# A change to a kernel

A Trainium2 kernel in Tile. Each change is traced through the code before it is run; then its result is given, and at the end why.

## The inputs

From the reference program:

~~~python
D_MODEL = 1024
BATCH = 1
SEQ = 1024
DEPTH = 2
CTX_LEN = 256
GRID_W = 64
BLOCK = 128
WINDOW = 128
ROPE_BASE = 10000.0
NORM_EPS = 1e-6
NEG_INF = -1e30
F32 = jnp.float32
MIX_W = D_MODEL
RW_HEAD = 64
RW_W = MIX_W // 4
RW_HEADS = RW_W // RW_HEAD
RW_DECAY_LORA = 32
RW_ICLR_LORA = 32
RW_GATE_LORA = 64
RW_GN_EPS = 64e-5
DF_W = MIX_W // 4
DF_HEADS = 4
DF_V = DF_W // DF_HEADS
DF_QK = DF_V // 2
GQ_W = MIX_W - RW_W - DF_W
GQ_HEAD = 64
GQ_HEADS = GQ_W // GQ_HEAD
GQ_KV = 2
GQ_GROUP = GQ_HEADS // GQ_KV
D_FF = ((8 * D_MODEL // 3 + 127) // 128) * 128
IN_SIZES = (RW_W, RW_W, RW_W, RW_GATE_LORA, 2 * RW_DECAY_LORA, 2 * RW_ICLR_LORA,
            DF_HEADS * 2 * DF_QK, DF_HEADS * 2 * DF_QK, DF_W,
            GQ_HEADS * GQ_HEAD, GQ_KV * GQ_HEAD, GQ_KV * GQ_HEAD)
IN_W = sum(IN_SIZES)
kernel_name = 'hybrid_rwkv7_diffattn_swa_prefix_dit'
_first_inputs = setup_inputs
_narrow_inputs = setup_inputs
~~~

The reference program's inputs, by name, type and shape:

~~~text
x: float32 [1, 1024, 1024]
c: float32 [1, 1024]
ctx: float32 [1, 256, 1024]
c_ctx: float32 [1024]
ada_w: float32 [2, 1024, 6144]
ada_b: float32 [2, 6144]
norm_g: float32 [2, 4, 1024]
w_in: float32 [2, 1024, 2496]
w_out: float32 [2, 1024, 1024]
rw_conv: float32 [2, 3, 768]
rw_w0: float32 [2, 2, 256]
rw_w_up: float32 [2, 2, 32, 256]
rw_a0: float32 [2, 2, 256]
rw_a_up: float32 [2, 2, 32, 256]
rw_g_up: float32 [2, 64, 256]
rw_k_k: float32 [2, 256]
rw_k_a: float32 [2, 256]
rw_r_k: float32 [2, 4, 64]
rw_ln_g: float32 [2, 256]
rw_ln_b: float32 [2, 256]
df_lambda: float32 [2, 4, 32]
df_norm_g: float32 [2, 64]
gq_sink: float32 [2, 8]
ff_w_gate: float32 [2, 1024, 2816]
ff_w_up: float32 [2, 1024, 2816]
ff_w_down: float32 [2, 2816, 1024]
ff_conv_w: float32 [2, 3, 2816]
ff_conv_b: float32 [2, 2816]
~~~

## The kernel

This version passes the check below. Parts that the changes do not touch are left out, as marked.

~~~python
# ... lines 1 to 3 stand in the diff
import concourse.bass as bass
import concourse.tile as tile
from concourse import mybir
from concourse._compat import with_exitstack
F32 = mybir.dt.float32
F32R = mybir.dt.float32r
BF16 = mybir.dt.bfloat16
I32 = mybir.dt.int32
AF = mybir.ActivationFunctionType
# ... lines 13 to 16 left out
D = 1024
T = 1280
NT = 10
NCTX = 2
KD = 8
DFF = 2816
NF = DFF // 128
NEPS = 1e-6
# ... lines 25 to 28 left out
DEPTH = 2
# ... lines 30 to 52 left out
OPX = (1, 3, 5, 7)
# ... lines 54 to 58 left out
BASE = ("hA0", "fB", "x", "xj", "h")
DLD = (1, 1)
OPB = 1, 3, 3
ED = "p"
EX = "v"
EY = "v"
EZ = "p"
ES = "p"
EM = "v"
E1 = "p"
E2 = "v"
E3 = "p"
E4 = "v"
# ... lines 72 to 74 left out
ODB = 1
XB = 2
# ... lines 77 to 79 left out
ADB = 0
# ... lines 81 to 91 left out
UB = 2
# ... lines 93 to 113 left out
    same = (t[:, None] // 64) == (t[None, :] // 64)
# ... lines 115 to 147 left out
class K:
# ... lines 149 to 153 left out
        self.dp = ec(tc.tile_pool(name="dram", bufs=1, space=DRAM))
        self.sp = ec(tc.tile_pool(name="small", bufs=1))
        self.uid = 0
        self.rs = None
# ... lines 158 to 161 left out
    def sbuf(self, name, tags=(), side="left"):
        es = ExitStack()
        p = es.enter_context(self.tc.tile_pool(name=name, bufs=1, reuse_waits="tile", side=side))
        for t in tags:
            self.pools[t] = p
            es.callback(self.pools.pop, t)
        if not tags:
            self.mp = p
        return es
    def psum(self, name, banks, side="left"):
        es = ExitStack()
        self.pp = p = es.enter_context(self.tc.tile_pool(name=name, bufs=1, space=PSUM, reuse_waits="tile", side=side))
        for n, (t, k) in banks.items():
            self.banks[n] = (p, t, k)
            es.callback(self.banks.pop, n, None)
        return es
    def al(self, tag, shape, bufs=1, dt=F32, n=None):
        return self.pools.get(tag, self.mp).tile(shape, dt, tag=tag, bufs=bufs, name=self.nm(n or tag))
    def sm(self, shape, tag, bufs=2, dt=F32):
        return self.sp.tile(shape, dt, tag=tag, bufs=bufs, name=self.nm(tag))
    def bk(self, n):
        pool, tag, bufs = self.banks[n if n in self.banks else None]
        return pool.tile([128, 512], F32, tag=tag, bufs=bufs, name=self.nm(n))
    def dram(self, shape, n):
        return self.dp.tile(shape, F32, name=n, tag=n)
    def load(self, out, in_, q=None):
        (q or self.nc.sync).dma_start(out=out, in_=in_)
    def rsqrt(self, y, ss, scale, eps, n, op1=ALU.add, tag="n"):
        v = self.nc.vector
        p = ss.shape[0]
        h = self.sm([128, 8], (tag if tag in "do" else "n") + "h", RB)[:p, :n]
        it = self.sm([128, 8], (tag if tag in "do" else "n") + "i", RB, I32)[:p, :n]
        t = self.sm([128, 8], (tag if tag in "do" else "n") + "t", RB)[:p, :n]
        v.tensor_scalar(out=t, in0=ss, scalar1=scale, scalar2=eps, op0=ALU.mult, op1=op1)
        v.tensor_scalar(out=it, in0=t.bitcast(I32), scalar1=1, scalar2=None, op0=ALU.arith_shift_right)
        v.tensor_scalar(out=y.bitcast(I32), in0=it, scalar1=-1.0, scalar2=float(0x5F3759DF), op0=ALU.mult, op1=ALU.add)
        v.tensor_scalar(out=h, in0=t, scalar1=-0.5, scalar2=None, op0=ALU.mult)
        for _ in range(3):
            if tag in RSP:
                v = self.nc.gpsimd
            v.tensor_tensor(out=t, in0=y, in1=y, op=ALU.mult)
            v.tensor_tensor(out=t, in0=t, in1=h, op=ALU.mult)
            if tag in RSP:
                v.tensor_scalar(out=t, in0=t, scalar1=1.5, scalar2=None, op0=ALU.add)
                v.tensor_tensor(out=y, in0=t, in1=y, op=ALU.mult)
            else:
                v.scalar_tensor_tensor(out=y, in0=t, scalar=1.5, in1=y, op0=ALU.add, op1=ALU.mult)
    def split(self, hi, lo, src, eh, el):
        nc = self.nc
        if eh == "a":
            nc.scalar.activation(hi, src, AF.Copy)
        elif eh == "v":
            nc.vector.tensor_copy(hi, src)
        else:
            nc.gpsimd.tensor_copy(hi, src)
        e = nc.vector if el == "v" else nc.gpsimd
        e.tensor_tensor(out=lo, in0=src, in1=hi, op=ALU.subtract)
    def mm3(self, out, lh, ll, rh, rl, first, last):
        mm = self.nc.tensor.matmul
        mm(out, lh, rh, start=first, stop=False)
        mm(out, lh, rl, start=False, stop=False)
        mm(out, ll, rh, start=False, stop=last)
# ... lines 224 to 227 left out
        self.scr_mod = [self.dram([2, 6144], f"scr_mod{l}") for l in range(DEPTH)]
# ... lines 229 to 243 left out
        nc.scalar.activation(t, r, AF.Tanh, scale=0.5)
        nc.vector.tensor_scalar(out=t, in0=t, scalar1=1.0, scalar2=0.5, op0=ALU.add, op1=ALU.mult)
        nc.vector.tensor_tensor(out=t, in0=t, in1=r, op=ALU.mult)
        ps = self.bk("c")
# ... lines 248 to 280 left out
        rows = self.al("xj", [128, 128], 1, n="brow")[:24]
        self.load(rows[0:16], a["ada_b"][0, 0:2048].rearrange("(r p) -> r p", p=128))
        self.load(rows[16:24], a["norm_g"][0, 0].rearrange("(r p) -> r p", p=128))
        pt = self.bk("modT")
# ... lines 285 to 287 left out
        pt = self.bk("modT")
# ... lines 289 to 304 left out
        A = self.sm([128, 2, 8], "modA", 2)
# ... lines 306 to 315 left out
        ps = self.bk("modT")
# ... lines 317 to 319 left out
        A = self.sm([128, 2, 8], "modA", 2)
# ... lines 321 to 335 left out
        ps = self.bk("par")
        nc.tensor.transpose(ps[:, :116], r, self.ident[:116, :116])
        self.pt = self.sm([128, 116], "pt", 1)
# ... lines 339 to 399 left out
    def xsrc(self, i, t):
        if i < 0:
            if t < NCTX:
                return self.a["ctx"][0, t * 128:(t + 1) * 128, :]
            return self.a["x"][0, (t - NCTX) * 128:(t - NCTX + 1) * 128, :]
        return self.scr_x[i][t * 128:(t + 1) * 128, :]
# ... lines 406 to 411 left out
        rs = self.sm([128, 4], "nrs", 2)
        xs = []
# ... lines 414 to 427 left out
    def norm_steps(self, src, tiles, A, SH, dst, one=None, hb=HB):
# ... lines 429 to 431 left out
        xs = self.norm_rows(src, tiles)
# ... lines 433 to 443 left out
    GROUPS = (((2, 3, 4), (0, 1)), ((5, 6, 7), (8, 9)))
# ... lines 445 to 449 left out
        tiles = self.GROUPS[g][half]
# ... lines 451 to 499 left out
        ps = self.bk("tm")
# ... lines 501 to 509 left out
        t1 = self.al("ra", [128, 512], 2)
# ... lines 511 to 520 left out
    def parts(self, x, src, n, w, d, scale=1.0):
# ... lines 522 to 545 left out
        last = l == DEPTH - 1
        late = []
        for base, cols in self.ATTN:
# ... lines 549 to 600 left out
        last = l == DEPTH - 1
        hv = (0,) if last and g == 0 else (1, 0)
        W = self.wchunk(l, [(512, 448)])
# ... lines 604 to 606 left out
        W = self.wchunk(l, [(0, 512)])
# ... lines 608 to 615 left out
        pair = []
# ... lines 617 to 627 left out
        A, SH = self.mod
# ... lines 629 to 637 left out
        for _ in self.attn_proj(l, 0, self.W0, done):
# ... lines 639 to 649 left out
        raw = self.al("raw" + x, [128, 3, 258], 1)
# ... lines 651 to 658 left out
        res = []
# ... lines 660 to 672 left out
        return dict(v=[self.al("rv", [128, T], 2) for _ in range(2)], pq=two(), kb=two(), R=None,
                    G=[None] * 20, wa={},
                    wc=self.sm([128, 20, 2, 2], "wc", 1),
                    bon=[self.sm([128, 20], "bonus", 2) for _ in range(2)])
    def rw_prep(self, st, ct, pr, last, x=""):
        nc = self.nc
        v, wc = st["v"][ct], st["wc"]
        vv, gp, act, mm = nc.vector, nc.gpsimd, nc.scalar, nc.tensor.matmul
        pt, ph = self.pt, self.ph
# ... lines 682 to 694 left out
        act.activation(sq, k, AF.Square, scale=kkw)
# ... lines 696 to 698 left out
        rs = self.sm([128, 4], "kkrs", 2)
# ... lines 700 to 704 left out
        vv.tensor_tensor(out=th, in0=pw.rearrange("p (i d c) -> p i d c", i=2, d=2),
                         in1=w0c.unsqueeze(1).broadcast_to([128, 2, 2, 128]), op=ALU.add)
        act.activation(th, th, AF.Tanh, scale=0.5)
        yield
        thh = tmp([128, 2, 2, 128], "thh", F32R)
        act.activation(thh, th, AF.Copy, bias=1.0)
        thl = tmp([128, 2, 2, 128], "thl", F32R)
        vv.scalar_tensor_tensor(out=thl, in0=th, scalar=1.0, in1=thh, op0=ALU.add, op1=ALU.subtract)
        rx = tm1([128, 4, 64], "rx")
        act.activation(rx, rs.unsqueeze(2).broadcast_to([128, 4, 64]), AF.Copy)
        ps = self.bk("kk")
# ... lines 716 to 718 left out
        vv.scalar_tensor_tensor(out=kk, in0=k, scalar=kkw, in1=ps[:, :256], op0=ALU.mult, op1=ALU.mult)
# ... lines 720 to 729 left out
        act.activation(kd, ta, AF.Identity, scale=ph[:, 4 + ct:5 + ct], bias=ph[:, 6 + ct:7 + ct])
        vv.tensor_tensor(out=kd, in0=kd, in1=kb2, op=ALU.mult)
        vv.scalar_tensor_tensor(out=ta, in0=ta, scalar=1.0, in1=kk.unsqueeze(1).broadcast_to([128, 2, 256]),
                                op0=ALU.add, op1=ALU.mult)
# ... lines 734 to 767 left out
        gp.tensor_tensor(out=bs, in0=kd[:, 0], in1=kd[:, 1], op=ALU.add)
        vv.scalar_tensor_tensor(out=bs, in0=bs, scalar=rkw, in1=r, op0=ALU.mult, op1=ALU.mult)
# ... lines 770 to 797 left out
        vv = nc.vector if INV[self.l][b] == "v" else nc.gpsimd
# ... lines 799 to 821 left out
        mm, vv = nc.tensor.matmul, nc.vector
# ... lines 823 to 825 left out
        pair = [self.bk("gram") for _ in range(2)]
# ... lines 827 to 833 left out
        for h, ps in enumerate(pair):
# ... lines 835 to 840 left out
        ps = self.bk("off")
# ... lines 842 to 876 left out
        mm, vv, act = nc.tensor.matmul, nc.vector, nc.scalar
# ... lines 878 to 894 left out
        ys = self.al("ys", [128, 512], 2)
# ... lines 896 to 942 left out
    def rw_readout(self, st, tiles, tag="rt", bufs=6, end=False):
        nc = self.nc
        vv, gp, act, mm = nc.vector, nc.vector if end else nc.gpsimd, nc.scalar, nc.tensor.matmul
# ... lines 946 to 953 left out
        gp.tensor_tensor(out=xm, in0=xm, in1=x1, op=ALU.add)
        x8 = xm.rearrange("p t (a v) -> p (t a) v", v=64)
        bc = lambda ap, n: ap.unsqueeze(2).broadcast_to([128, n, 64])
        vv.tensor_reduce(out=m, in_=x8, axis=AX.X, op=ALU.add)
        vv.tensor_scalar(out=m, in0=m, scalar1=1.0 / 64, scalar2=None, op0=ALU.mult)
        gp.tensor_tensor(out=x8, in0=x8, in1=bc(m, 8), op=ALU.subtract)
        sq = tmp([128, 8, 64], "gsq")
        act.activation(sq, x8, AF.Square)
        vs, rs = self.al("rvs", [128, 8], 2), self.al("rrs", [128, 8], 2)
        vv.tensor_reduce(out=vs, in_=sq, axis=AX.X, op=ALU.add)
        self.rsqrt(rs, vs, 1.0 / 64, GEPS, 8, tag="g")
        yield
        gp.tensor_tensor(out=x8, in0=x8, in1=bc(rs, 8), op=ALU.mult)
# ... lines 967 to 977 left out
        gp.tensor_tensor(out=x8, in0=x8, in1=bv.rearrange("p t a v -> p (t a) v"), op=ALU.add)
# ... lines 979 to 982 left out
        vv.tensor_tensor(out=xm, in0=pg.rearrange("p (t c) -> p t c", t=2), in1=xm, op=ALU.mult)
# ... lines 984 to 993 left out
    def together(*gs):
        gs = list(gs)
        while gs:
            for g in list(gs):
                if next(g, gs) is gs:
                    gs.remove(g)
# ... lines 1000 to 1014 left out
        st = self.st = self.rw_begin()
# ... lines 1016 to 1023 left out
        st = self.st
# ... lines 1025 to 1055 left out
        tg(read((2, 9), end=True))
# ... lines 1057 to 1069 left out
        ps = self.bk(bank)
# ... lines 1071 to 1078 left out
        ps = self.bk(bank)
# ... lines 1080 to 1132 left out
        for _ in range(3):
# ... lines 1134 to 1138 left out
        vv, act, gp, mm = nc.vector, nc.scalar, nc.gpsimd, nc.tensor.matmul
        last = l == DEPTH - 1
# ... lines 1141 to 1258 left out
    def gq_units(self, l, late):
        nc = self.nc
        vv, act, gp, mm = nc.vector, nc.scalar, nc.gpsimd, nc.tensor.matmul
        t1 = 2 if l == DEPTH - 1 else 0
        units = []
        H = [{}, {}]
        for qt, g in ((qt, g) for qt in range(t1, NT) for g in range(2)):
            hs = H[g]
            def head(g=g, hs=hs):
# ... lines 1268 to 1276 left out
                raw = self.al("hA0", [128, NT, 64], 8, n="gvr")
                self.load(raw, self.scr_v[4 + g].rearrange("(t p) d -> p t d", p=128))
                v = [self.al(t, [128, n, 129], b, F32R, "gv") for t, n, b in (("hA0", 5, 8), ("fB", 4, 8), ("gv", 1, 2))]
                for x, r in zip(v, (raw[:, 0:5], raw[:, 5:9], raw[:, 9:10])):
                    gp.memset(x[:, :, 64:65].bitcast(F32), 1.0)
                    self.split(x[:, :, 0:64], x[:, :, 65:129], r, "v", "p")
                hs["v"] = [x[:, i] for x in v for i in range(x.shape[1])]
            us = {}
            kts = [0, 1] + (list(range(max(qt - 1, 2), min(qt + 1, NT - 1) + 1)) if qt >= NCTX else [])
            def scores(g=g, qt=qt, kts=kts, us=us, hs=hs, head=head):
# ... lines 1287 to 1293 stand in the diff
                    self.cast(self.band3, self.a["k_band"])
                src = self.scr_gq[qt, :, 4 * g:4 * g + 4]
                self.cast(q1.rearrange("p (h t) -> p h t", h=4), src)
                self.cast(q2[0:64].rearrange("p (h t) -> p h t", h=4), src[0:64])
                nloc = len(kts) - 2
                m2 = self.al("gmx", [128, 2, 4], 2)
                def prod(o, h, k0, n):
                    hc = slice(h * 128, h * 128 + 128)
# ... lines 1302 to 1366 left out
    def post(self, y, ss, rs, gate, x, out, junk):
        nc = self.nc
        for h in range(2):
            j = self.al(junk, [128, 512], UB if junk == "fu" else 1, BF16)
            nc.scalar.activation(j, y[h], AF.Square, accum_out=ss[:, h:h + 1])
        nc.vector.tensor_tensor(out=ss[:, 2:3], in0=ss[:, 0:1], in1=ss[:, 1:2], op=ALU.add)
        self.rsqrt(rs, ss[:, 2:3], 1.0 / D, NEPS, 1, tag="o")
        for h in range(2):
            c = slice(h * 512, h * 512 + 512)
            t = self.al("cv", [128, 512], 2, n="po")
            nc.vector.scalar_tensor_tensor(out=t, in0=y[h], scalar=rs, in1=gate[:, c], op0=ALU.mult, op1=ALU.mult)
# ... lines 1378 to 1385 stand in the diff
            rt, rb = dict(wl=("wraw", 3), wraw=("xj", 1)).get(t, ("wr", 2))
            r = self.al(rt, [128, 512], rb, n="wr")
            self.load(r, self.a["w_out"][l, k * 128:(k + 1) * 128, h * 512:h * 512 + 512])
            if t == "fraw":
                hi, lo = (self.al(t, [128, 512], 2, F32R, n) for n in ("oh", "ol"))
            else:
                w = self.al(t, [128, 2, 512], bufs[t], F32R, "ow")
# ... lines 1393 to 1396 left out
    def outproj(self, l, src, dst, A2):
        nc = self.nc
        last = l == DEPTH - 1
        W, done = self.W, 0
        blk, todo = self.ffn_first(dst, *A2)
        rest = todo[-1][1]
        self.rs, sums = self.sm([128, NT], "rows", 2), self.sm([128, 2, NT], "rsum", 1)
        def rows(t0, t1):
# ... lines 1405 to 1415 stand in the diff
                    k = 4 * b + i
                    nc.tensor.transpose(ps[:, i * 128:i * 128 + 128], y[:, k * 128:k * 128 + 128], self.ident)
                p3 = ps.rearrange("p (k t) -> p k t", k=4)
                nc.scalar.activation(yh[:, 4 * b:4 * b + 4], p3, AF.Copy)
                nc.vector.tensor_tensor(out=yl[:, 4 * b:4 * b + 4], in0=p3, in1=yh[:, 4 * b:4 * b + 4], op=ALU.subtract)
            return x, yh, yl
        tiles = list(range(NCTX if last else 0, NT))
        nxt = head(tiles[0])
        for t in tiles:
            x, yh, yl = nxt
# ... lines 1426 to 1439 stand in the diff
                for h in range(2):
                    nc.scalar.activation(self.al(junk, [128, 512], UB if junk == "fu" else 1, BF16), x[:, h * 512:h * 512 + 512], AF.Square, accum_out=sums[:, h, t:t + 1])
            ready = [p for p in todo if p[1] <= done]
            if ready:
# ... lines 1444 to 1452 stand in the diff
        def finish():
            end()
            rows(rest, NT)
        return blk, finish
    FFN = (
        ((322, (((0, 1), ((0, 1, 0, 256),)), ((2, 3, 4), ((0, 258, 0, 64), (1, 0, 64, 320)))),
# ... lines 1459 to 1468 stand in the diff
        return {b: [self.al(t, [128, 2, n], 8, F32R, "h" + b) for _ in range(4)]
                for b, t in (("11", "hA0"), ("21", "hA0"), ("22", "fB"), ("T3", "fB"))}
    def ffn_first(self, src, A, SH):
        n, subs, zeros, halo, nb = self.FFN[self.l][0]
        blk = self.ffn_blocks(0)
        for half, z in zeros:
            for b in ("22", "T3") if half else ("11", "21"):
# ... lines 1476 to 1482 stand in the diff
        for t in tiles:
            x = (self.al("x", [128, D], self.xb) if slots is None else self.al(slots, [128, D], 3, n="x"))[:r]
            self.load(x, self.xsrc(src, t)[:r])
            self.nc.vector.tensor_scalar(out=x, in0=x, scalar1=self.rs[:r, t:t + 1], scalar2=None, op0=ALU.mult)
            xs.append(x)
        return xs
    def ffn_part(self, src, tiles, segs, A, SH, blk):
# ... lines 1490 to 1492 left out
        xs = self.ffn_rows(src, tiles, r)
        for kk in range(4):
            low = {}
            for b, k in enumerate((kk, kk + 4)):
                ps = self.bk("hTp")
                for i, x in enumerate(xs):
                    nc.tensor.transpose(ps[:, i * 128:i * 128 + r], x[:, k * 128:k * 128 + 128], self.ident[:r, :r])
# ... lines 1500 to 1506 stand in the diff
                        self.split(o[:, 0, c0:c0 + w], o[:, 1, c0:c0 + w], h, "v", "p")
                    if half == 0:
                        put("21" if b else "11")
                    elif b == 0:
                        low[c0] = h
                    else:
                        put("22")
                        nc.gpsimd.tensor_tensor(out=h, in0=h, in1=low[c0], op=ALU.subtract)
                        put("T3")
            yield
    def ffn_second(self, src, A, SH):
        nc = self.nc
        vv, gp = nc.vector, nc.gpsimd
        n, subs, zeros, halo, _ = self.FFN[self.l][1]
        xs = [self.ffn_rows(src, ts, slots="wraw" if i else None) for i, (ts, _) in enumerate(subs)]
# ... lines 1522 to 1526 left out
        blk = self.ffn_blocks(1)
        for b in ("T1", "T2", "T4"):
            blk[b] = []
        for x, (ts, segs) in zip(xs, subs):
            for kk in range(4):
                for b, k in enumerate((kk, kk + 4)):
# ... lines 1533 to 1535 left out
                    for half, c0, t0, w in segs:
                        nc.scalar.activation(raws[kk][:, half, b, c0:c0 + w], ps[:, t0:t0 + w], AF.Identity,
                                             scale=A[:, 0, k:k + 1], bias=SH[:, 0, k:k + 1])
        for kk, r in enumerate(raws):
# ... lines 1540 to 1554 left out
            for b, x in (("T1", t14[:, :, 0]), ("T2", t2), ("T4", t14[:, :, 1])):
                blk[b].append(x)
        return blk
    def ffn_T(self, blk):
        vv, gp = self.nc.vector, self.nc.gpsimd
        n = self.FFN[self.l][0][0]
        for b in ("T1", "T2", "T4"):
# ... lines 1562 to 1573 stand in the diff
            gp.tensor_tensor(out=r[:, 1], in0=r[:, 1], in1=b21[:, 1], op=ALU.subtract)
            t = self.al("T14", [128, 2, 2, n], 4, F32R)
            self.split(t[:, 0], t[:, 1], r, "a", "v")
            for b, x in (("T1", t[:, :, 0]), ("T2", t2), ("T4", t[:, :, 1])):
                blk[b].append(x)
    PROD = dict(P1=("11", "11"), P2=("12", "21"), P3=("S4", "22"), P4=("22", "T4"), P5=("S1", "T1"), P6=("S2", "T2"), P7=("S3", "T3"))
# ... lines 1580 to 1585 stand in the diff
        last = l == DEPTH - 1
        nm = self.nm
        ft = lambda sh, tag, bufs, dt=F32: self.al(tag, sh, bufs, dt)
        fb = lambda n: self.bk(n)
        lay = self.FFN[l]
        n = lay[0][0]
        W = 2 * n
        m = slice(1, W - 1)
        eng = lambda e: vv if e == "v" else gp
        self.ffn_T(nxt)
        before()
        nrs = None if last else self.sm([128, NT], "rows", 2)
        for g in range(2):
            blk = nxt
            tiles = [(t, p[0][0] * n + p[0][1] + 128 * j) for ts, p in lay[g][1] for j, t in enumerate(ts)]
            ys = []
# ... lines 1602 to 1688 stand in the diff
                t = ft([128, W], "cv", 2)
                gp.tensor_scalar(out=t[:, m], in0=raw[:, m], scalar1=w3[1], scalar2=bb, op0=ALU.mult, op1=ALU.add)
                vv.scalar_tensor_tensor(out=t[:, m], in0=raw[:, 0:W - 2], scalar=w3[0], in1=t[:, m], op0=ALU.mult, op1=ALU.add)
                vv.scalar_tensor_tensor(out=t[:, m], in0=raw[:, 2:W], scalar=w3[2], in1=t[:, m], op0=ALU.mult, op1=ALU.add)
                act.activation(t[:, m], t[:, m], AF.Silu)
                eng(EM).tensor_tensor(out=t[:, m], in0=q[:, m], in1=t[:, m], op=ALU.mult)
                g2 = ft([128, 2, W], "ahl", 3, F32R)
# ... lines 1696 to 1706 left out
            def down(f0, fin=iter(()), side=iter(())):
                for i, (t, c) in enumerate(tiles):
                    for h in range(2):
# ... lines 1710 to 1712 left out
                        hs = slice(h * 512, h * 512 + 512)
# ... lines 1714 to 1798 left out
    def run(self):
        for l in range(DEPTH):
# ... lines 1801 to 1804 left out
            if l == 0:
                base = self.sbuf("base0", BASE)
                in_a = self.sbuf("ina0", ("aw", "ab", "am"))
# ... lines 1808 to 1814 left out
            in_a = self.sbuf(f"inc{l}", ("stg",))
# ... lines 1816 to 1823 left out
            df_p = self.psum(f"pd{l}", {**{n: ("x", XB) for n in (("ds", "op") if ADB else ("ds", "ada", "op"))}, **{n: ("o", ODB) for n in (("od", "yTo", "o") if ODB + XB > 3 else ("od", "yTo"))}}, "right")
# ... lines 1825 to 1833 left out
            ada = self.ada(1, range(8, 24), 4) if last else K.chain(self.ada(0, range(8, 24), 4), self.ada(1, range(8), 4))
            late = []
            units = self.df_units(l, late)
            with self.tc.high_priority(HPO[l]) if HPO[l] else ExitStack():
                K.blend((self.streams(units, late, LEAD[l], AHD[l]), sum(u[2] + u[3] for u in units)),
                        (ada, ADS[l] * (16 if last else 24)))
            for es in (p_m, p_r, mx_b, mx_a, df_s):
# ... lines 1841 to 1850 stand in the diff
            late = []
# ... lines 1852 to 1864 stand in the diff
            ff_t = self.sbuf(f"fft{l}", ("T2", "T14"), "right")
            with self.psum(f"pf{l}", {"m": ("m", 4), "hTp": ("m", 4)}, "right"):
# ... lines 1867 to 1874 stand in the diff
CONSTS = ["k_ident", "k_gmask", "k_tri", "k_cols", "k_band", "k_mask8", "k_rope_df", "k_rope_gq"]
@with_exitstack
def kernel_body(ctx: ExitStack, tc: tile.TileContext, *args):
    names = ARGS + CONSTS
    K(ctx, tc, dict(zip(names, args)), args[-1]).run()
def kernel(**inputs):
    import concourse.bacc as _bacc
    import concourse.tile as _tile
# ... lines 1883 to 1887 left out
    for name in ARGS + CONSTS:
        arr = np.ascontiguousarray(np.asarray(inputs[name] if name in ARGS else hc[name]))
        arrays[f"in_{name}_dram"] = arr
        args.append(nc.dram_tensor(f"in_{name}_dram", arr.shape, _mybir.dt.from_np(arr.dtype), kind="ExternalInput").ap())
    args.append(nc.dram_tensor("out_0_dram", (1, 1024, 1024), F32, kind="ExternalOutput").ap())
# ... lines 1893 to 1896 left out
~~~

## The check

Each version is built for the chip and then run in the instruction-level simulator with its race detector on. The run must end, and the outputs must be finite and agree with the reference within bounds. A version can fail by a data race, a semaphore race, a deadlock, NaN or inf, wrong values, a read of memory that it has not written, or a refusal by the build. The simulator fills memory that was never written with NaN and refuses most reads of bytes that still belong to an earlier tile. Tile gives a tile its slot at its first write; tiles of one tag take their slots in the order in which the code first writes them, while other ready work may be reordered; a deadlock over slots is found when the kernel is built.

## Change 1, to the kernel above

~~~diff
--- before.py
+++ after.py
@@ -1,3 +1,4 @@
+import itertools
 import math
 from contextlib import ExitStack
 import numpy as np
@@ -1287,7 +1288,7 @@
                 if qt == t1:
                     head()
                 KH, KL = hs["K"]
-                q = self.al("x", [128, 2, 512], 3, F32R, "gq")
+                q = self.al(*(("x" if qt % 2 else "fraw", [128, 2, 512], 2) if l == DEPTH - 1 else ("x", [128, 2, 512], 3)), F32R, "gq")
                 q1, q2 = us["q1"], us["q2"] = q[:, 0], q[:, 1]
                 if qt >= NCTX and self.band3 is None:
                     self.band3 = self.al("band3", [128, 384], 1, F32R)
@@ -1378,8 +1379,11 @@
             nc.gpsimd.tensor_tensor(out=x[:, c], in0=x[:, c], in1=t, op=ALU.add)
         self.load(out, x)
     def op_weights(self, l):
-        slots = ["fwh"] * 3 + ["fraw"] + ["dh"] * 2 + ["dl"] * 2 + ["yacc"] * 5 + ["wl"] * 2 + ["wraw"]
-        bufs = dict(fwh=3, fraw=2, wraw=3, dh=2, dl=2, yacc=5, wl=3)
+        if l == DEPTH - 1:
+            slots = ["wo"] * 8 + ["fwh"] * 3 + ["wo"] + ["wl"] * 3 + ["wraw"]
+        else:
+            slots = ["fwh"] * 3 + ["fraw"] + ["dh"] * 2 + ["dl"] * 2 + ["yacc"] * 5 + ["wl"] * 2 + ["wraw"]
+        bufs = dict(fwh=3, fraw=2, wraw=3, dh=2, dl=2, yacc=5, wl=3, wo=9)
         self.W = [[], []]
         for i, t in enumerate(slots):
             h, k = divmod(i, KD)
@@ -1405,11 +1409,11 @@
             nc.vector.tensor_tensor(out=sums[:, 0, t0:t1], in0=sums[:, 0, t0:t1], in1=sums[:, 1, t0:t1], op=ALU.add)
             self.rsqrt(self.rs[:, t0:t1], sums[:, 0, t0:t1], 1.0 / D, NEPS, t1 - t0)
         def head(t):
-            y = self.al("y", [128, D], OPB[1])
+            y = self.al("fraw", [128, D], 2, n="y") if last else self.al("y", [128, D], OPB[1])
             self.load(y, self.scr_y[t * 128:t * 128 + 128, :])
-            x = self.al("ahl", [128, D], 3, n="xr")
+            x = self.al("ahl", [128, D], 2 if last else 3, n="xr")
             self.load(x, self.xsrc(src, t))
-            yh, yl = (self.al("yt", [128, KD, 146], 4, F32R, n)[:, :, :128] for n in ("yh", "yl"))
+            yh, yl = (self.al("yt", [128, KD, 128 if last else 146], 4, F32R, n)[:, :, :128] for n in ("yh", "yl"))
             for b in range(2):
                 ps = self.bk("yTo")
                 for i in range(4):
@@ -1426,14 +1430,13 @@
             if t in (0, NCTX):
                 gate = self.al("dr", [128, D], 1, n="gate")
                 self.load(gate, self.scr_mod[l][1 if t < NCTX else 0, 2048:3072].partition_broadcast(128))
-            o = []
-            for h in range(2):
-                ps = self.bk("op" if t in OPX else "b")
+            o = [None, None]
+            for h in (1, 0) if last and t == NT - 1 else (0, 1):
+                o[h] = ps = self.bk("op" if t in OPX else "b")
                 for k in range(KD):
                     self.mm3(ps, yh[:, k], yl[:, k], W[h][k][0], W[h][k][1], k == 0, k == KD - 1)
                     if h == 0 and k == 3 and t + 1 < NT:
                         nxt = head(t + 1)
-                o.append(ps)
             def end(t=t, o=o, gate=gate, x=x, junk="xj" if t == NT - 1 else "fu"):
                 self.post(o, self.sm([128, 4], "oss", 3), self.sm([128, 1], "ors", 3), gate, x,
                           self.scr_x[dst][t * 128:t * 128 + 128, :], junk)
@@ -1444,9 +1447,11 @@
                 todo.remove(ready[0])
                 rows(*ready[0][:2])
                 self.together(ready[0][2])
-            if t < NT - 1:
+            if last or t < NT - 1:
                 end()
                 done = t + 1
+        if last:
+            return blk, todo, rows
         for t0, t1, p in todo:
             rows(t0, t1)
             self.together(p)
@@ -1459,10 +1464,8 @@
           ((0, 0), (0, 257), (1, 321)), (1, 320), 5),
          (322, (((5, 6, 7), ((0, 2, 0, 320), (1, 0, 320, 64))), ((8, 9), ((1, 64, 0, 256),))),
           ((0, 0), (1, 320), (1, 321)), (0, 1), None)),
-        ((258, (((2, 3), ((0, 2, 0, 256),)), ((4, 5), ((1, 0, 0, 256),))),
-          ((0, 0), (0, 1), (1, 257)), (1, 256), 6),
-         (258, (((6, 7), ((0, 2, 0, 256),)), ((8, 9), ((1, 0, 0, 256),))),
-          ((0, 0), (1, 256), (1, 257)), (0, 1), None)),
+        ((512, (((2, 3), ((0, 0, 0, 256),)), ((4, 5), ((0, 256, 0, 256),)), ((6, 7), ((1, 0, 0, 256),)), ((8, 9), ((1, 256, 0, 256),))),
+          (), None, None),),
     )
     def ffn_blocks(self, g):
         n = self.FFN[self.l][g][0]
@@ -1476,7 +1479,8 @@
                 for t in blk[b]:
                     self.nc.gpsimd.memset(t[:, :, z:z + 1].bitcast(F32), 0.0)
         self.edge = self.sm([128, KD], "edge", 1)
-        subs += ((nb,), ((*halo, 0, 1),)),
+        if halo:
+            subs += ((nb,), ((*halo, 0, 1),)),
         return blk, [(ts[0], ts[-1] + 1, self.ffn_part(src, ts, segs, A, SH, blk)) for ts, segs in subs]
     def ffn_rows(self, src, tiles, r=128, slots=None):
         xs = []
@@ -1500,7 +1504,7 @@
                 for half, c0, t0, w in segs:
                     h = (self.al("xj", [128, 512], 1, n="h12") if half > b else self.al("h", [128, 384], HB))[:, :w]
                     nc.scalar.activation(h, ps[:, t0:t0 + w], AF.Identity, scale=A[:, s, k:k + 1], bias=SH[:, s, k:k + 1])
-                    if tiles[-1] == (4, 5)[self.l] and half and r > 1:
+                    if self.l == 0 and tiles[-1] == 4 and half and r > 1:
                         nc.gpsimd.tensor_copy(self.edge[:, k:k + 1], h[:, w - 1:w])
                     def put(name):
                         o = blk[name][kk]
@@ -1562,12 +1566,12 @@
             blk[b] = []
         for kk in range(4):
             b11, b21, b22, t3 = (blk[b][kk] for b in ("11", "21", "22", "T3"))
-            s = self.al("fraw", [128, 2, n], 2, n="ts")
+            s = self.al(*(("cv", [128, 2, n], 4) if self.l == DEPTH - 1 else ("fraw", [128, 2, n], 2)), n="ts")
             vv.tensor_tensor(out=s, in0=t3, in1=b11, op=ALU.add)
             vv.tensor_tensor(out=s[:, 0], in0=s[:, 0], in1=s[:, 1], op=ALU.add)
             t2 = self.al("T2", [128, 2, n], 4, F32R)
             self.split(t2[:, 0], t2[:, 1], s[:, 0], "a", "p")
-            r = self.al("x", [128, 2, n], 3, n="ts")
+            r = self.al("x", [128, 2, n], self.xb, n="ts")
             vv.tensor_tensor(out=r[:, 0], in0=b22[:, 0], in1=s[:, 0], op=ALU.subtract)
             gp.tensor_tensor(out=r[:, 1], in0=s[:, 0], in1=b21[:, 0], op=ALU.subtract)
             vv.tensor_tensor(out=r[:, 0], in0=r[:, 0], in1=b22[:, 1], op=ALU.add)
@@ -1580,6 +1584,181 @@
     ORDER = ("P1", "P2", "P6", "P3", "P7", "P4", "P5")
     FIRST = ("P1", "P2", "P3", "P7", "P6", "P4", "P5")
     LAST = ("P6", "P5", "P4", "P1", "P2", "P3", "P7")
+    def gate_up(self, f, order, blk, res):
+        nc, a, l = self.nc, self.a, self.l
+        vv, act, gp = nc.vector, nc.scalar, nc.gpsimd
+        ft = lambda sh, tag, bufs, dt=F32: self.al(tag, sh, bufs, dt)
+        n = self.FFN[l][0][0]
+        W = 2 * n
+        eng = lambda e: vv if e == "v" else gp
+        wg, wu = (ft([128, KD, 128], "wraw", 3) for _ in range(2))
+        for w, nme in ((wg, "ff_w_gate"), (wu, "ff_w_up")):
+            self.load(w, a[nme][l, :, f * 128:f * 128 + 128].rearrange("(k p) c -> p k c", p=128))
+        pair = lambda: (ft([128, KD, 128], "fwh", 3, F32R), ft([128, KD, 128], "wl", 3, F32R))
+        wt = {}
+        def blocks(names, p):
+            for i, b in enumerate(names):
+                wt[b] = [x[:, 4 * i:4 * i + 4] for x in p]
+        x = pair()
+        self.split(*x, wg, "a", EX)
+        blocks(("11", "12"), x)
+        s1 = ft([128, 4, 128], "ws", 1)
+        eng(E1).tensor_tensor(out=s1, in0=wu[:, 0:4], in1=wu[:, 4:8], op=ALU.add)
+        eng(E3).tensor_tensor(out=wu[:, 0:4], in0=wg[:, 0:4], in1=wu[:, 0:4], op=ALU.subtract)
+        eng(E2).tensor_tensor(out=wg[:, 0:4], in0=s1, in1=wg[:, 0:4], op=ALU.subtract)
+        eng(E4).tensor_tensor(out=wg[:, 4:8], in0=wg[:, 4:8], in1=wg[:, 0:4], op=ALU.subtract)
+        y = pair()
+        self.split(*y, wg, "a", "p" if l == DEPTH - 1 else EY)
+        blocks(("S2", "S4"), y)
+        z = pair()
+        self.split(*z, wu, "a", EZ)
+        blocks(("S3", "22"), z)
+        s = ft([128, 4, 128], "fsh", 1, F32R), ft([128, 4, 128], "fsl", 1, F32R)
+        self.split(*s, s1, "a", ES)
+        blocks(("S1",), s)
+        raw, q = ft([128, W], "fraw", 2), None
+        u = ft([128, n], "fu", UB)
+        r1, r2 = raw[:, :n], raw[:, n:]
+        P = {}
+        def add(o, x, y, op=ALU.add):
+            vv.tensor_tensor(out=o, in0=x, in1=y, op=op)
+        for p in order:
+            wb, hb = self.PROD[p]
+            (wh, wl), h = wt[wb], blk[hb]
+            ps = P[p] = self.bk(next(self.mb))[:, :n]
+            for k in range(4):
+                self.mm3(ps, wh[:, k], wl[:, k], h[k][:, 0], h[k][:, 1], k == 0, k == 3)
+            if order is self.LAST:
+                if p == "P6":
+                    act.activation(u, ps, AF.Copy)
+                elif p == "P5":
+                    q = ft([128, W], *(("cv", 4) if l == DEPTH - 1 else ("fraw", 2)))
+                    q2 = q.rearrange("p (a c) -> p a c", a=2)
+                    add(r2, u, ps)
+                    add(q[:, n:], u, ps)
+                elif p == "P4":
+                    add(q[:, :n], u, ps, ALU.subtract)
+                elif p == "P1":
+                    act.activation(r1, ps, AF.Copy)
+                    add(r2, r2, ps)
+                    add(q2, q2, ps.unsqueeze(1).broadcast_to([128, 2, n]))
+                elif p == "P2":
+                    add(r1, r1, ps)
+                elif p == "P3":
+                    add(r2, r2, ps)
+                elif p == "P7":
+                    add(q2, q2, ps.unsqueeze(1).broadcast_to([128, 2, n]))
+            elif p == "P1":
+                act.activation(u, ps, AF.Copy)
+            elif p == "P2":
+                add(r1, u, ps)
+                if order is self.FIRST:
+                    yield
+            elif p == "P6":
+                add(u, u, ps)
+                if "P3" in P:
+                    add(r2, u, P["P3"])
+                    add(u, u, P["P7"])
+            elif p == "P3" and "P6" in P:
+                add(r2, u, ps)
+            elif p == "P7":
+                if "P6" in P:
+                    add(u, u, ps)
+                else:
+                    yield
+            elif p == "P4":
+                q = ft([128, W], *(("cv", 4) if l == DEPTH - 1 else ("fraw", 2)))
+                add(q[:, :n], u, ps, ALU.subtract)
+            elif p == "P5":
+                add(r2, r2, ps)
+                add(q[:, n:], u, ps)
+        res += [raw, q]
+    def ffn_last(self, l, src, A, SH, blk, todo, rows):
+        nc, a = self.nc, self.a
+        vv, act, gp = nc.vector, nc.scalar, nc.gpsimd
+        ft = lambda sh, tag, bufs, dt=F32: self.al(tag, sh, bufs, dt)
+        n = self.FFN[l][0][0]
+        W = 2 * n
+        scr = [self.dram([128, W], f"scr_act{f}") for f in range(NF)]
+        def tail(f, raw, q):
+            w3 = [self.pt[:, 28 + NF * t + f:29 + NF * t + f] for t in range(3)]
+            t = ft([128, W], "cv", 4)
+            act.activation(t, raw, AF.Identity, scale=w3[1], bias=self.pt[:, 94 + f:95 + f])
+            vv.scalar_tensor_tensor(out=t[:, 1:W], in0=raw[:, 0:W - 1], scalar=w3[0], in1=t[:, 1:W], op0=ALU.mult, op1=ALU.add)
+            vv.scalar_tensor_tensor(out=t[:, 0:W - 1], in0=raw[:, 1:W], scalar=w3[2], in1=t[:, 0:W - 1], op0=ALU.mult, op1=ALU.add)
+            act.activation(t, t, AF.Silu)
+            gp.tensor_tensor(out=t, in0=q, in1=t, op=ALU.mult)
+            gp.dma_start(out=scr[f], in_=t)
+        res = [[], []]
+        st = [self.gate_up(f, self.FIRST, blk, res[f]) for f in range(2)]
+        next(st[0])
+        for t0, t1, p in todo:
+            rows(t0, t1)
+            K.together(p)
+        next(st[1])
+        yield
+        self.ffn_T(blk)
+        next(st[0])
+        for f in range(NF):
+            if f > 1:
+                res.append([])
+                st.append(self.gate_up(f, self.LAST if f == NF - 1 else self.ORDER, blk, res[f]))
+            K.together(st[f])
+            tail(f, *res[f])
+        yield
+        def operands(f, t0):
+            r, x = ft([128, D], "dr", 3), ft([128, 512], "ar", 3)
+            self.load(r, a["ff_w_down"][l, f * 128:f * 128 + 128, :])
+            self.load(x, scr[f][:, t0:t0 + 512])
+            g, d = ft([128, 2, 512], "ag", 3, F32R), ft([128, 2, D], "dd", 3, F32R)
+            self.split(d[:, 0], d[:, 1], r, "a", "v")
+            self.split(g[:, 0], g[:, 1], x, "a", "p")
+            return g, d
+        gate = self.al("fB", [128, D], 8, n="gate")
+        self.load(gate, self.scr_mod[l][0, 5120:6144].partition_broadcast(128))
+        sums, rs = self.sm([128, 3, 8], "fss", 1), self.sm([128, 8], "frs", 1)
+        def end(t, y, x):
+            for h in range(2):
+                act.activation(self.al("xj", [128, 512], 1, BF16), y[h], AF.Square, accum_out=sums[:, h, t:t + 1])
+            vv.tensor_tensor(out=sums[:, 2, t:t + 1], in0=sums[:, 0, t:t + 1], in1=sums[:, 1, t:t + 1], op=ALU.add)
+            self.rsqrt(rs[:, t:t + 1], sums[:, 2, t:t + 1], 1.0 / D, NEPS, 1, tag="o")
+            for h in range(2):
+                c = slice(512 * h, 512 * h + 512)
+                o = self.al("hA0", [128, 512], 8, n="res")
+                vv.scalar_tensor_tensor(out=o, in0=y[h], scalar=rs[:, t:t + 1], in1=gate[:, c], op0=ALU.mult, op1=ALU.mult)
+                gp.tensor_tensor(out=o, in0=o, in1=x[:, c], op=ALU.add)
+                gp.dma_start(out=self.out[0, t * 128:t * 128 + 128, c], in_=o)
+        late = []
+        for t0 in (0, 4):
+            xs = []
+            for t in range(t0, t0 + 4):
+                xs.append(self.al("fB", [128, D], 8, n="res"))
+                self.load(xs[-1], self.xsrc(src, NCTX + t))
+            acc = [[self.bk(b) for b in ("m", "b")] for _ in range(4)]
+            def products(i, f, g, d):
+                for h in range(2):
+                    hs = slice(512 * h, 512 * h + 512)
+                    self.mm3(acc[i][h], g[:, 0, 128 * i:128 * i + 128], g[:, 1, 128 * i:128 * i + 128],
+                             d[:, 0, hs], d[:, 1, hs], f == 0, f == NF - 1)
+            for f in range(NF - 2):
+                g, d = operands(f, 128 * t0)
+                for i in range(4):
+                    products(i, f, g, d)
+                if late:
+                    end(*late.pop(0))
+            ops = [(f, *operands(f, 128 * t0)) for f in (NF - 2, NF - 1)]
+            for i in range(4):
+                for o in ops:
+                    products(i, *o)
+                y = acc[i]
+                if t0 == 0:
+                    s = self.al("hA0", [128, 2, 512], 8, n="ys")
+                    act.activation(s[:, 0], y[0], AF.Copy)
+                    vv.tensor_copy(s[:, 1], y[1])
+                    late.append((t0 + i, (s[:, 0], s[:, 1]), xs[i]))
+                else:
+                    end(t0 + i, y, xs[i])
+        yield
     def ffn(self, l, src, A, SH, dst, nxt, before):
         nc, a = self.nc, self.a
         vv, act, gp, mm = nc.vector, nc.scalar, nc.gpsimd, nc.tensor.matmul
@@ -1602,87 +1781,9 @@
             gact = {}
             wd = {}
             def steps(f, order):
-                wg, wu = (ft([128, KD, 128], "wraw", 3) for _ in range(2))
-                for w, nme in ((wg, "ff_w_gate"), (wu, "ff_w_up")):
-                    self.load(w, a[nme][l, :, f * 128:f * 128 + 128].rearrange("(k p) c -> p k c", p=128))
-                pair = lambda: (ft([128, KD, 128], "fwh", 3, F32R), ft([128, KD, 128], "wl", 3, F32R))
-                wt = {}
-                def blocks(names, p):
-                    for i, b in enumerate(names):
-                        wt[b] = [x[:, 4 * i:4 * i + 4] for x in p]
-                x = pair()
-                self.split(*x, wg, "a", EX)
-                blocks(("11", "12"), x)
-                s1 = ft([128, 4, 128], "ws", 1)
-                eng(E1).tensor_tensor(out=s1, in0=wu[:, 0:4], in1=wu[:, 4:8], op=ALU.add)
-                eng(E3).tensor_tensor(out=wu[:, 0:4], in0=wg[:, 0:4], in1=wu[:, 0:4], op=ALU.subtract)
-                eng(E2).tensor_tensor(out=wg[:, 0:4], in0=s1, in1=wg[:, 0:4], op=ALU.subtract)
-                eng(E4).tensor_tensor(out=wg[:, 4:8], in0=wg[:, 4:8], in1=wg[:, 0:4], op=ALU.subtract)
-                y = pair()
-                self.split(*y, wg, "a", EY)
-                blocks(("S2", "S4"), y)
-                z = pair()
-                self.split(*z, wu, "a", EZ)
-                blocks(("S3", "22"), z)
-                s = ft([128, 4, 128], "fsh", 1, F32R), ft([128, 4, 128], "fsl", 1, F32R)
-                self.split(*s, s1, "a", ES)
-                blocks(("S1",), s)
-                raw, q = ft([128, W], "fraw", 2), None
-                u = ft([128, n], "fu", UB)
-                r1, r2 = raw[:, :n], raw[:, n:]
-                P = {}
-                def add(o, x, y, op=ALU.add):
-                    vv.tensor_tensor(out=o, in0=x, in1=y, op=op)
-                for p in order:
-                    wb, hb = self.PROD[p]
-                    (wh, wl), h = wt[wb], blk[hb]
-                    ps = P[p] = self.bk("m")[:, :n]
-                    for k in range(4):
-                        self.mm3(ps, wh[:, k], wl[:, k], h[k][:, 0], h[k][:, 1], k == 0, k == 3)
-                    if order is self.LAST:
-                        if p == "P6":
-                            act.activation(u, ps, AF.Copy)
-                        elif p == "P5":
-                            q = ft([128, W], "fraw", 2)
-                            q2 = q.rearrange("p (a c) -> p a c", a=2)
-                            add(r2, u, ps)
-                            add(q[:, n:], u, ps)
-                        elif p == "P4":
-                            add(q[:, :n], u, ps, ALU.subtract)
-                        elif p == "P1":
-                            act.activation(r1, ps, AF.Copy)
-                            add(r2, r2, ps)
-                            add(q2, q2, ps.unsqueeze(1).broadcast_to([128, 2, n]))
-                        elif p == "P2":
-                            add(r1, r1, ps)
-                        elif p == "P3":
-                            add(r2, r2, ps)
-                        elif p == "P7":
-                            add(q2, q2, ps.unsqueeze(1).broadcast_to([128, 2, n]))
-                    elif p == "P1":
-                        act.activation(u, ps, AF.Copy)
-                    elif p == "P2":
-                        add(r1, u, ps)
-                        if order is self.FIRST:
-                            yield
-                    elif p == "P6":
-                        add(u, u, ps)
-                        if "P3" in P:
-                            add(r2, u, P["P3"])
-                            add(u, u, P["P7"])
-                    elif p == "P3" and "P6" in P:
-                        add(r2, u, ps)
-                    elif p == "P7":
-                        if "P6" in P:
-                            add(u, u, ps)
-                        else:
-                            yield
-                    elif p == "P4":
-                        q = ft([128, W], "fraw", 2)
-                        add(q[:, :n], u, ps, ALU.subtract)
-                    elif p == "P5":
-                        add(r2, r2, ps)
-                        add(q[:, n:], u, ps)
+                res = []
+                yield from self.gate_up(f, order, blk, res)
+                raw, q = res
                 yield
                 w3 = [self.pt[:, 28 + NF * t + f:29 + NF * t + f] for t in range(3)]
                 bb = self.pt[:, 94 + f:95 + f]
@@ -1841,10 +1942,17 @@
                 es.close()
             base = self.sbuf(f"base{l + 1}", BASE)
             in_a = self.sbuf(f"keep{l}", ("fwh", "fraw"))
-            ff_a = self.sbuf(f"ffa{l}", ("dr", "dh", "dl", "yacc"))
-            at_s = self.sbuf(f"at{l}")
-            ff_r = self.sbuf(f"ffr{l}", ("ahl", "cv", "fu"), "right")
-            op_e = self.sbuf(f"ope{l}", ("y", "yt"), "right")
+            if last:
+                self.xb = 2
+                at_s = self.sbuf(f"at{l}")
+                ff_r = self.sbuf(f"ffr{l}", ("fu",), "right")
+                ff_w = self.sbuf(f"ffw{l}", ("wo", "dr"), "right")
+                op_e = self.sbuf(f"ope{l}", ("yt", "ahl", "cv"), "right")
+            else:
+                ff_a = self.sbuf(f"ffa{l}", ("dr", "dh", "dl", "yacc"))
+                at_s = self.sbuf(f"at{l}")
+                ff_r = self.sbuf(f"ffr{l}", ("ahl", "cv", "fu"), "right")
+                op_e = self.sbuf(f"ope{l}", ("y", "yt"), "right")
             p_b = self.psum(f"pb{l}", {n: ("b", 4) for n in (None, "gs", "mT", "yT")})
             p_o = self.psum(f"po{l}", {"o": ("o", 1)} if ODB + XB == 3 else {})
             self.gq_consts()
@@ -1852,13 +1960,19 @@
             with self.tc.high_priority(HPG[l]) if HPG[l] else ExitStack():
                 K.together(self.streams(self.gq_units(l, late), late, GQL[l], AHG[l]))
             steps = self.op_weights(l)
-            for _ in range(13):
+            for _ in range(12 if last else 13):
                 next(steps)
             p_o.close()
             at_s.close()
             ff_c = self.sbuf(f"ffc{l}", ("wraw", "wl", "ws", "fsh", "fsl"))
             K.together(steps)
             A2 = self.modT(l, 1)
+            self.mb = itertools.cycle(("m", "b") if last else ("m",))
+            if last:
+                self.last_layer(l, src, mid, A2, df_p, op_e, ff_w)
+                for es in (ff_r, p_b, ff_c, in_a, base):
+                    es.close()
+                break
             hT, end = self.outproj(l, src, mid, A2)
             df_p.close()
             op_e.close()
@@ -1867,8 +1981,18 @@
                 self.ffn(l, mid, *A2, dst, hT, end)
             for es in (ff_t, ff_r, p_b, ff_c, ff_a):
                 es.close()
-        in_a.close()
-        base.close()
+    def last_layer(self, l, src, mid, A2, df_p, op_e, ff_w):
+        blk, todo, rows = self.outproj(l, src, mid, A2)
+        df_p.close()
+        with self.psum(f"pf{l}", {"m": ("m", 4)}, "right"):
+            ffn = self.ffn_last(l, mid, *A2, blk, todo, rows)
+            next(ffn)
+            op_e.close()
+            ff_w.close()
+            with self.sbuf(f"fft{l}", ("T2", "T14", "cv"), "right"):
+                next(ffn)
+            with self.sbuf(f"ffd{l}", ("dr", "dd", "ar", "ag"), "right"):
+                next(ffn)
 ARGS = ["x", "c", "ctx", "c_ctx", "ada_w", "ada_b", "norm_g", "w_in", "w_out", "rw_conv", "rw_w0", "rw_w_up",
         "rw_a0", "rw_a_up", "rw_g_up", "rw_k_k", "rw_k_a", "rw_r_k", "rw_ln_g", "rw_ln_b", "df_lambda",
         "df_norm_g", "gq_sink", "ff_w_gate", "ff_w_up", "ff_w_down", "ff_conv_w", "ff_conv_b"]
~~~

### Trace

1. Hunks in order.
- Import of `itertools`.
- `q` in `scores`: layer 1 uses tag "x" (2 bufs) for odd `qt` and "fraw" (2) for even.
- `op_weights`: layer 1 gets tag "wo" (9 bufs).
- `head`: `y` moves to "fraw", "ahl" drops to 2, "yt" narrows to 128.
- `outproj`: `o` is indexed by h, the last tile runs h in order (1, 0), `end()` runs for t = 9, and it returns early with `todo, rows`.
- `FFN[1]`: one group with n = 512, no zeros, no halo.
- `ffn_first` and `ffn_part`: halo and edge become conditional.
- `ffn_T`: `s` uses "cv" (4), `r` uses `self.xb`.
- New `gate_up` and `ffn_last`: DRAM `scr_act{f}`; PSUM "m" and "b"; tags "cv", "dr", "ar", "ag", "dd", "fB", "hA0".
- `steps` delegates to `gate_up`.
- `run`: other pools, 12 steps, `self.mb`, `last_layer`.

2. `q`. Units run two g per `qt`: qt=2 takes both fraw slots, qt=3 both x slots, qt=4 fraw again. Size is 2·512·4 = 4096 B. "fraw" lives in `keep{l}`, opened before the units. Each ring's order follows the code. The rest of `scores` is left out; no printed line extends a `q` beyond its unit.

3. `op_weights`. Slots are 8+3+1+3+1 = 16. Twelve steps cover indices 0 to 11 (wo×8, fwh×3, wo), whose pools are open. Index 12 is the first "wl", and `ff_c` opens before it. "wo" stages through "wr" in `at{l}`, still open for those twelve. "wl" stages through "wraw", and the final "wraw" through "xj". wo count is 9, bufs 9. W[0] is all wo; W[1] is fwh×3, wo, wl×3, wraw. No slot is overrun.

4. `outproj`. Could `head(t+1)` be skipped by the reversed order? Only t = 9 is reversed, and `t + 1 < NT` is false there. `o[h] = ps` keeps halves straight for `post`. Start and stop flags depend on k only, each group in its own bank. ahl: x(t) and x(t+1) are live; x(t+2) is loaded after end(t). Two suffice. yt holds 4 halves of 4096 B.
`todo` ends are 4, 6, 8, 10. At t=4 done is 4, so part (2,4) runs; t=6 and t=8 take the next two. (8,10) remains and is run in `ffn_last` by `rows(8,10)`, after end(9) has written `sums[:, :, 9]` and scr_x. Closed.

5. FFN layout. Parse: `FFN[1]` is a one-element tuple whose entry has five fields, which matches the unpacking. Half 0 columns 0..255 come from tiles 2,3 and 256..511 from 4,5; half 1 likewise from 6,7 and 8,9. All 512 columns of 11, 21, 22 and T3 are written, so nothing unwritten is read. For half 1, b=0 keeps `low[c0]` in "xj", and b=1 uses it in the same kk.
Does the convolution keep its edges? Raw column 511 is followed by token 512 at column 512, so `raw[:, 0:W-1]` into `t[:, 1:W]` is the left neighbour. t[0] lacks w0 and t[1023] lacks w2, which equals the zeros that the old layout placed at both ends.

6. Names and pools. "hTp" is absent from the new `pf`; `bk` falls back to None, tag "b". PSUM is 4 "m" + 4 "b" = 8 banks, with `p_o` and `df_p` closed. SBUF right: fu, ffw, op_e, closed op_e then ffw, in stack order. The first `next(ffn)` touches wraw, fwh, wl, ws, fsh, fsl, fraw, fu, x, xj and h; all are in open pools. "cv" is not used until `fft` reopens it. "dr" returns in `ffd`.

7. Space. Base and keep: hA0 32768, fB 32768, x 8192, fwh 12288, fraw 8192 = 94208. Right: fu 4096, wo 36864, dr 4096, yt 16384, ahl 8192, cv 4096 = 73728. Together 167936. The old set, with yacc 20480, dh and dl 16384, yt 18688, y 12288, ahl about 12384, x 12288, hA0 and fB about 41280 and fwh 12288, already makes 146080; adding fraw (at least 8192), dr (at least 4096), fu 4096 and cv (at least 4128) gives 166592 or more. That is near the new sum. `ff_c` adds 30720: 198656 before xj, h and the small pool, against about 212,800 usable. The phase with T2 16384, T14 32768 and cv 16384 is 4096 lower, and the down phase (55296) lower still. The remainder cannot be formed from printed lines.

8. Gate/up sequence. st[0] runs P1 (m), P2 (b), yield; st[1] the same. st[1]'s second and third fwh/wl pairs wait for st[0]'s P3, P6, P4 and P7. Is that a cycle? st[0]'s P3, P7 and P6 need its own weights, blk and `ffn_T`, none of which needs a later fwh, wl, wraw or fsh tile. st[0]'s P3 and P7 banks wait for P6 in another bank; at most three are pending. fraw: raw0 and raw1; raw2 waits for tail(0). cv: s0..s3, q0, t0, q1, t1 on four slots, each released by earlier code. f=2..20 use ORDER with no yield, since P6 precedes P7; f=21 uses LAST, whose algebra matches the removed body. `res += [raw, q]` extends the caller's list in place. No cycle appears.

9. `tail`. ACT takes scale and bias as [128,1] operands from `pt`; the Trainium skill's "ScalarE: Activation LUTs" page allows pointer scale and bias. The GpSimd product reads SBUF only. The DRAM write precedes `operands`' load of the same tile, so Tile orders it.

10. Down. acc takes m,b four times: eight banks. For f=0 `start` holds, for f=21 `stop`. The f=20,21 pair needs 2 of 3 slots. Token columns are 128·t0 + 128·i, residual `xsrc(src, NCTX+t)`, output row t·128: consistent. Round two's acc[0] waits for the ys copies.
fB: gate + 4 + 4 = 9 tiles on 8 slots. Does the ninth load hang? It waits for xs[0], released by the first late `end`, which comes later in code. That `end` needs ys, gate, sums and hA0 slots, not fB. The operand loads are other tags and may be scheduled ahead. The residual 7 is needed only at the close. No cycle.
hA0: ys×4, then two "res" per end; the fifth res reuses ys0, free by then.
GpSimd never reads PSUM: `o` is written by VectorE first.

11. Remainder. `self.edge` is unwritten and unread in layer 1. `ffn_second` is no longer reached there. `self.xb` for layer 0 is set in unseen lines, but the shared "x" ring already fed both users. `self.out` is defined out of sight. At `break`, ff_r, p_b, ff_c, in_a and base close in an allowed order.

12. Weighing. No fault is established. The riskiest new access is the ninth fB tile; it is closed by `if late: end(*late.pop(0))`, which does not depend on that tile. Left-over risks are space and a slot-order refusal at build. The forecast is a pass.

Verdict before the run: it passes the check (chance of passing: 79 in 100).

### Result

The version passed the check. It also gave the right result on a Trainium2 chip.

## Why change 1 passed

A near version deadlocked:

~~~text
DeadlockException: Deadlock detected!
Tile gate8181_39527 (needed by I-39528, InstDMACopy from kernel.py::189) is waiting for a slot of tag 'fB' of pool 'base2' (bufs=8); all of that tag's slots are held by h227433_35317, h227434_35318, h227435_35319, h227436_35320, hT37437_35321, hT37438_35322, hT37439_35323, hT37440_35324.
Tile fsh7705_36588 (needed by I-36590, InstActivation from kernel.py::213) is waiting for a slot of tag 'fsh' of pool 'ffc1' (bufs=1); all of that tag's slots are held by fsh7669_36450.
[cut]
~~~

From that version to this one:

~~~diff
--- before.py
+++ after.py
@@ -1567,5 +1567,5 @@
         for kk in range(4):
             b11, b21, b22, t3 = (blk[b][kk] for b in ("11", "21", "22", "T3"))
-            s = self.al("fraw", [128, 2, n], 2, n="ts")
+            s = self.al(*(("cv", [128, 2, n], 4) if self.l == DEPTH - 1 else ("fraw", [128, 2, n], 2)), n="ts")
             vv.tensor_tensor(out=s, in0=t3, in1=b11, op=ALU.add)
             vv.tensor_tensor(out=s[:, 0], in0=s[:, 0], in1=s[:, 1], op=ALU.add)
~~~

The place where it could most easily have broken is `ffn_T`, called in `ffn_last` while two feature steps are half done. `next(st[0])` and `next(st[1])` each run the `FIRST` order up to the yield after P2, where `add(r1, u, ps)` has first written `raw`. So both `fraw` slots are held. Each `raw` is released only by its `tail`, after P6, P4 and P5, and those products read T2, T4 and T1, which `ffn_T` builds from `s`.

If `s` also took `fraw` with two slots, it would wait for a `raw` that waits for `s`. That rule comes from the check's text: a slot is given at first write, in code order. The line that prevents it takes `("cv", [128, 2, n], 4)` in the last layer. The `fft` pool opens `cv` just before, so its four slots are free.

The near version differs in that line alone and deadlocks in the build. The printed part shows waits that likely follow from it: `fsh7705_36588` waits for `fsh7669_36450`, since S1 is read by P5, which needs T1; `gate8181_39527` waits for `fB` slots held by the h22 and hT3 blocks, which later P3 and P7 still have to read. The `fraw` wait itself is not in the printed part.

The trace in hindsight. Step 8 decided it, though only partly: it lists raw0 and raw1 on `fraw` and s0 to s3 on `cv`, but never says that `s` on `fraw` would close a cycle. Step 12 ranks the ninth `fB` tile as riskiest instead.

Step 7 is false in "adding fraw (at least 8192)": with n = 258 the printed old uses reach 2064 B, so 4128 B for two. "fu 4096" is 2 × 1032 = 2064 B, and "hA0 and fB about 41280" is 20640 + 16512 = 37152 B by the printed uses. Its lower bound of 166592 becomes 156368 B; the new sums recount correctly.

Steps 2, 7 and 11 rested on left-out lines for `scores`, the remaining space and `self.xb`. The build and run settle those doubts, and the `fB` and `hA0` rings of step 10.

To carry over. When a generator is started before the code that prepares its later operands, list which slots its paused state already holds, and check that the preparing code takes no tile from a tag that is full until the generator finishes.
